# A change to a kernel

A Trainium2 kernel in raw Bass. Each change is traced through the code before it is run; then its result is given, and at the end why.

## The inputs

From the reference program:

~~~python
D_MODEL = 2048
BATCH = 1
SEQ = 256
DEPTH = 1
MEM_LEN = 256
EPS = 1e-6
POOL_WINDOWS = (2, 4, 8, 16)
POOL_GROUP_DIM = D_MODEL // 8
POOL_DIM = POOL_GROUP_DIM * len(POOL_WINDOWS)
HGRN_DK = 128
HGRN_DV = 128
HGRN_HEADS = D_MODEL // 256
HGRN_DIM = HGRN_HEADS * HGRN_DK
MIX_DIM = POOL_DIM + HGRN_DIM
IN_DIM = POOL_DIM + 4 * HGRN_DIM
CHUNK = 64
XATTN_HEADS = 4
XATTN_HEAD_DIM = D_MODEL // XATTN_HEADS
N_GROUPS = 4
EXPERTS_PER_GROUP = 4
N_EXPERTS = N_GROUPS * EXPERTS_PER_GROUP
TOP_K_INNER = 2
D_EXPERT = D_MODEL // 4
DEPTH_2 = 2
GRID_W = 64
D_MIX = D_MODEL
N_MIXERS = 4
D_GROUP = D_MIX // N_MIXERS
HEAD_DIM = 64
N_NA_HEADS = D_GROUP // HEAD_DIM
N_RET_HEADS = D_GROUP // HEAD_DIM
N_FFT_GROUPS = 4
FFT_GROUP_DIM = D_GROUP // N_FFT_GROUPS
NA_KH_MAX = 8
NA_KW = 16
RET_CHUNK = 128
CONV_WIDTH = 31
ROPE_BASE = 10000.0
N_IN_PIECES = 13
D_IN = N_IN_PIECES * D_GROUP
_drawn_inputs = setup_inputs
def setup_inputs(seed=0):
    out = dict(first_inputs(seed))
    for name, value in second_inputs(seed + 1).items():
        if name != "x":
            out[name + "_2"] = value
    return out
def setup_inputs(seed=0):
    import zlib
    import numpy as np
    out = dict(_drawn_inputs(seed))
    spreads = {}
    factors = {'norm_mix': 2.734,
     'pool_scale': 3.293,
     'hgrn_norm': 3.107,
     'norm_xattn': 4.638,
     'norm_mem': 8.0,
     'norm_ffn': 3.586,
     'norm_g_2': 8.0,
     'b_ada_2': 6.231,
     'na_rel_bias_2': 8.0,
     'conv_b_2': 8.0,
     'conv_ln_g_2': 8.0,
     'conv_ln_b_2': 8.0,
     'final_g_2': 5.522}
    for name, (base, spread) in spreads.items():
        noise = np.random.default_rng([zlib.crc32(name.encode()), seed]).standard_normal(out[name].shape)
        drawn = base * np.exp(spread * noise) if base else spread * noise
        out[name] = __import__('jax').numpy.asarray(drawn.astype(out[name].dtype))
    for name, factor in factors.items():
        out[name] = (out[name] * factor).astype(out[name].dtype)
    return out
~~~

## The kernel

This version passes the check below. Parts that the changes do not touch are left out, as marked.

~~~python
from contextlib import ExitStack
import numpy as np
import concourse.bass as bass
from concourse import mybir
F32 = mybir.dt.float32
F16 = mybir.dt.float16
ALU = mybir.AluOpType
ACT = mybir.ActivationFunctionType
AX = mybir.AxisListType
P = 128
T = 256
TT = T // P
D = 2048
KC = D // P
EPS = 1e-6
W_SCALE = 256.0
BLK = 2048
# ... lines 18 to 20 left out
HEADS = 8
# ... lines 22 to 25 left out
X_DH = D // X_HEADS
# ... lines 27 to 33 left out
GRID_W, NA_KW, NA_KH = 64, 16, 8
REL_H, REL_W = 2 * NA_KH - 1, 2 * NA_KW - 1
TAPS = 31
DH = 64
NEG = -1.0e30
def constants():
# ... lines 40 to 44 left out
    norm = 1.0 / np.sqrt(T * P)
    for name, m in (("dft_cos", np.cos(ang) * norm), ("dft_nsin", -np.sin(ang) * norm)):
        out[name] = m.reshape(TT, P, T).transpose(1, 0, 2).reshape(P, TT * T)
    half = DH // 2
# ... lines 49 to 52 left out
    for m in range(P):
        if m % DH < half:
# ... lines 55 to 65 left out
    out["unflip"] = ((p[:, None] // GRID_W == p[None, :] // GRID_W) & (p[:, None] % GRID_W == GRID_W - 1 - p[None, :] % GRID_W)) * DH ** 0.5
    out["causal"] = (p[:, None] % SUB <= np.arange(SUB)[None, :]) * 1.0
    out["prio"] = np.tile(np.arange(4, 0, -1), (P, 1))
    out["pair"] = (p[:, None] // DH == p[None, :] // DH) * 1.0
# ... lines 70 to 73 left out
ROWS = [("norm_mix", 16), ("pool_scale", 8), ("hgrn_lb_logits", 16), ("hgrn_norm", 1), ("norm_xattn", 16),
        ("norm_mem", 16), ("norm_ffn", 16), ("norm_final", 16), ("c_2", 16), ("norm_g_2", 32),
        ("b_ada_2", 96), ("conv_w_2", 248), ("conv_b_2", 8), ("conv_ln_g_2", 8), ("conv_ln_b_2", 8),
        ("final_g_2", 16)]
N_ROWS = sum(n for _, n in ROWS)
ROW_TILES = -(-N_ROWS // P)
STREAM = [("w_in", 40, True), ("pool_w", 1, False), ("w_out", 16, True), ("wk", 16, True), ("wv", 16, True),
          ("wq", 16, True), ("wo", 16, True), ("moe", 12 * N_EXP, True)]
# ... lines 82 to 84 left out
def places():
    out, b, s = {}, 0, 0
    for name, n, split in STREAM:
        out[name] = (b, s, n)
        b, s = b + n, s + n * split
    return out
def bank_uses():
    out, used = {}, [0] * 4
    for name, n, split in STREAM:
# ... lines 94 to 96 left out
        elif split:
# ... lines 98 to 100 left out
def build(nc, A, table, const_at, window_counts, out, dbg=()):
    ctx = ExitStack()
    with ctx:
# ... lines 104 to 106 left out
        def S(name):
            if name not in sems:
                sems[name] = ctx.enter_context(nc.semaphore(name))
            return sems[name]
# ... lines 111 to 120 left out
        XT = sb("XT", [P, KC, T])
# ... lines 122 to 125 left out
        Z = sb("Z", [P, 52, T])
        Y = sb("Y", [P, KC, T])
        W = sb("W", [P, 4 * BLK])
        w0, w1, w2, w3 = (W[:, k * BLK:(k + 1) * BLK] for k in range(4))
        CT = sb("CT", [P, table.shape[1]])
        PR = w3[:, 0:ROW_TILES * P].rearrange("p (a b) -> p a b", b=P)
        PCt = sb("PCt", [P, ROW_TILES, P])
        PC = PCt[:, :, :].rearrange("p a b -> p (a b)")
        ones = sb("ones", [P, P])
        eps = sb("eps", [P, 1])
# ... lines 136 to 141 left out
        SM = sb("SM", [P, 64])
        LG = sb("LG", [P, 96])
        NAS = sb("NAS", [P, 32])
# ... lines 145 to 147 left out
        RO = H[:, BLK:BLK + 2 * T].rearrange("p (c t) -> p c t", t=T)
        GB = ctx.enter_context(nc.psum_tensor("GB", [P, 4, 512], F32))
        MB = ctx.enter_context(nc.psum_tensor("MB", [P, 4, 512], F32))
        def const(name, rows=P):
            at, n = const_at[name]
            return CT[0:rows, at:at + n]
        ident = const("ident")
# ... lines 155 to 158 left out
        def col(name, i=0, n=1):
            return PC[:, row_at[name] + i:row_at[name] + i + n]
# ... lines 161 to 164 left out
        Zn = Z[:, 32:48, :]
# ... lines 166 to 168 left out
        def taken(eng, ph, j, i=0):
            b = at[ph][0] + j
            eng.wait_ge(raw_taken[b % RAW], b // RAW + 1 + i)
        def done(eng, ph, j, i=0):
# ... lines 173 to 177 left out
        LIN = {"w_in": ("w_in", None), "w_out": ("w_out", None), "wk": ("xattn_wk", None), "wv": ("xattn_wv", None),
               "wq": ("xattn_wq", None), "wo": ("xattn_wo", None)}
        for l in range(LAYERS):
            LIN |= {f"z{l}": ("w_in_2", l), f"mix{l}": ("w_out_2", l)}
        AFTER = {}
        names = [n for n, _, _ in STREAM]
        for a, b in zip(names, names[1:] + ["end"]):
            AFTER[a] = b
# ... lines 186 to 195 stand in the diff
                n = int(np.prod(shape[1:]))
                dst = raw[:, b % RAW, 0:n].rearrange("p (c n) -> p c n", n=shape[-1])
                sp.dma_start(dst, src).then_inc(raw_full[b % RAW], 16)
            def linear(ph, pieces=None):
                name, l = LIN[ph]
                w = A[name][l or 0].rearrange("(h c p) n -> h p c n", c=8, p=P)
                before = 0
                for start, end in pieces or [(0, at[ph][2] // 4)]:
                    with sp.Fori(0, end - start) as i:
                        for j in range(4):
                            load(ph, j + 4 * before, w[j % 2][:, :, bass.ds(i * 512 + start * 512 + j // 2 * 256, 256)], [P, 8, 256], i)
                    before += end - start
            linear("w_in")
            load("pool_w", 0, A["pool_w"].rearrange("o g (c p) n -> p (o g c) n", p=P), [P, 8, 256])
            for ph in ("w_out", "wk", "wv", "wq", "wo"):
                linear(ph)
# ... lines 212 to 214 left out
            def load_moe(j, i, src):
                b = at["moe"][0] + j
                sp.wait_ge(raw_taken[b % RAW], b // RAW + 3 * i)
                dst = raw[:, b % RAW, :].rearrange("p (a c n) -> p a c n", a=1, n=src.shape[-1])
                sp.dma_start(dst, src).then_inc(raw_full[b % RAW], 16)
# ... lines 220 to 227 left out
            with sp.Fori(0, N_EXP - 1) as i:
# ... lines 229 to 232 left out
            for l in range(LAYERS):
                linear(f"z{l}", [(EARLY, PIECES), (0, EARLY)])
                load(f"fft{l}", 0, A["w_fft_2"][l].rearrange("(c p) n -> p c n", p=P), [P, 4, 512])
                load(f"pw{l}", 0, A["conv_w_pw_2"][l].rearrange("(c p) n -> p c n", p=P), [P, 4, 512])
                linear(f"mix{l}")
            sp.wait_ge(S("out_rows"), 8)
            sp.dma_start(out.rearrange("o (a p) d -> p (o a) d", p=P),
                         chunks(W[:, 0:2 * BLK]).rearrange("p (a c) t -> p a (c t)", a=TT)).then_inc(S("stored"), 16)
            sp.wait_ge(S("stored"), 16)
        @block.gpsimd
        def _(gp):
            gp.memset(ones[:, :], 1.0).then_inc(S("fills"), 1)
            gp.memset(eps[:, :], EPS).then_inc(S("fills"), 1)
            gp.memset(PR[:, ROW_TILES - 1, :], 0.0).then_inc(S("fills"), 1)
            gp.wait_ge(S("fills"), 3)
            loads = 0
            for name, n in ROWS:
# ... lines 250 to 254 left out
                while r < n:
                    k = min(n - r, P - (a + r) % P)
                    gp.dma_start(PR[(a + r) % P:(a + r) % P + k, (a + r) // P, :], v[r:r + k]).then_inc(S("rows_in"), 16)
                    loads += 1
                    r += k
            assert loads == N_LOADS
# ... lines 261 to 264 left out
            gp.wait_ge(S("cols"), ROW_TILES)
# ... lines 266 to 277 left out
            bias = W[:, 0:2 * BLK].rearrange("p (q h k) -> p q h k", q=TT, k=T)
            mask = const("na_mask")
            for l in range(LAYERS):
                gp.wait_ge(S("hid_free"), 1) if l == 0 else gp.wait_ge(S("na_sc"), HEADS * l)
                rb = A["na_rel_bias_2"]
                for h in range(HEADS):
                    for r in range(T // GRID_W):
                        src = bass.AP(rb.tensor, ((l * HEADS + h) * REL_H + NA_KH - 1 - r) * REL_W + NA_KW - GRID_W,
                                      [[1, GRID_W], [REL_W, T // GRID_W], [1, GRID_W]])
                        q = r * GRID_W % P
                        dst = bias[q:q + GRID_W, r * GRID_W // P, h].rearrange("p (a k) -> p a k", k=GRID_W)
                        gp.dma_start(dst, src).then_inc(S("bias_in"), 16)
                gp.wait_ge(S("bias_in"), 16 * HEADS * (T // GRID_W) * (l + 1))
                gp.wait_ge(S("consts"), 16)
                for q in range(TT):
                    gp.tensor_tensor(bias[:, q], bias[:, q], mask[:, None, :].broadcast_to([P, HEADS, T]), ALU.add).then_inc(S("bias_masked"), 1)
        @block.scalar
        def _(act):
            def split(ph, j, i=0):
                b, s = at[ph][0] + j, at[ph][1] + j
# ... lines 298 to 304 stand in the diff
                                   ACT.Copy, scale=INV).then_inc(bank_free[u], 1)
                def body(i, first):
                    for u in range(2):
                        if not (first and u == 0):
                            split(ph, 2 * u, i)
                            split(ph, 2 * u + 1, i)
                        if z is not None and not (first and u == 0):
                            evict(1 - u, i - 1 + u)
                n = at[ph][2] // 4
                body(0, True)
# ... lines 315 to 326 stand in the diff
                if ph is not None:
                    split(ph, 1)
                act.wait_ge(S("norm_var"), n + 1)
                act.activation(nstd, ssum, ACT.Sqrt).then_inc(S("norm_std"), 1)
            def norm_parts(k):
                for g in range(4):
                    act.wait_ge(S("norm_h"), 4 * k + g + 1)
                    act.activation(xh[:, 4 * g:4 * g + 4, :], Zn[:, 4 * g:4 * g + 4, :], ACT.Copy).then_inc(S("norm_hi"), 1)
# ... lines 335 to 353 stand in the diff
            act.activation(Z[:, 16:24, :], Z[:, 16:24, :], ACT.Sigmoid).then_inc(S("f_sig"), 1)
            act.wait_ge(S("cols"), ROW_TILES)
            act.wait_ge(S("lb_diff"), 1)
            act.activation(SM[:, 8:16], SM[:, 0:8], ACT.Sigmoid).then_inc(S("lb"), 1)
            act.activation(SM[:, 16:24], SM[:, 0:8], ACT.Sigmoid, scale=-1.0).then_inc(S("lb"), 1)
            act.activation(Z[:, 8:16, :], Z[:, 8:16, :], ACT.Silu).then_inc(S("q_silu"), 1)
            act.activation(Z[:, 32:40, :], Z[:, 32:40, :], ACT.Silu).then_inc(S("g_silu"), 1)
            for g in range(4):
                act.wait_ge(S("v_tr"), g + 1)
                act.activation(Z[:, 40 + 2 * g:42 + 2 * g, :].rearrange("p c t -> p (c t)"), MB[:, g, :], ACT.Copy).then_inc(S("v_rows"), 1)
            act.wait_ge(S("k_ready"), 1)
            act.activation(Z[:, 16:24, :], Z[:, 16:24, :], ACT.Ln).then_inc(S("log_f"), 1)
            for c in range(8):
                act.wait_ge(S("pool_mm"), 1)
                act.activation(Y[:, c, :], MB[:, c // 2, c % 2 * T:c % 2 * T + T], ACT.Copy, scale=col("pool_scale", c)).then_inc(S("pool_out"), 1)
            F = Z[:, 16:24, :].rearrange("p h t -> p (h t)")
            EO = Z[:, 48:52, :].rearrange("p h t -> p (h t)")
            Y1 = Y[:, 8:16, :].rearrange("p h t -> p (h t)")
            act.wait_ge(S("exponents"), 3)
            act.activation(w2, F, ACT.Exp).then_inc(S("exp_q"), 1)
            act.wait_ge(S("exp_q"), 1)
            act.activation(F, F, ACT.Exp, scale=-1.0).then_inc(S("exp_k"), 1)
            act.activation(EO, EO, ACT.Exp).then_inc(S("exp_k"), 1)
            act.activation(Y1, Y1, ACT.Exp).then_inc(S("exp_k"), 1)
            act.activation(H0, w1, ACT.Exp).then_inc(S("exp_a"), 1)
            act.wait_ge(S("state_k"), 1)
            for g in range(4):
                act.wait_ge(S("kt_tr"), g + 1)
                act.activation(w0[:, g * 512:g * 512 + 512], MB[:, 2 + g % 2, :], ACT.Copy).then_inc(S("kt_rows"), 1)
            Fh = Z[:, 16:24, :]
            ahead_of("w_out")
            for a in range(TT):
                act.wait_ge(S("o_done"), a + 1)
                act.activation(Fh[:, :, a * P:a * P + P], MB[:, 0:2, :].rearrange("p b (h t) -> p (b h) t", t=P), ACT.Copy).then_inc(S("o_copied"), 1)
# ... lines 388 to 394 stand in the diff
                act.wait_ge(S("x_tr"), 8 + g + 1)
                act.activation(Y[:, g % 4 * 4:g % 4 * 4 + 4, g // 4 * P:g // 4 * P + P],
                               MB[:, g % 4, :].rearrange("p (c t) -> p c t", t=P), ACT.Copy).then_inc(S("x_t"), 1)
# ... lines 398 to 415 stand in the diff
                    act.activation(p[:, h, a, :], MB[:, h % 2, a * T:a * T + T], ACT.Exp, bias=NAS[:, 4 * h + a:4 * h + a + 1],
                                   scale=X_DH ** -0.5, accum_out=NAS[:, 4 * h + 2 + a:4 * h + 3 + a]).then_inc(S("x_exp"), 1)
            for h in range(X_HEADS):
                act.wait_ge(S("x_ptr"), h + 1)
                act.activation(pT[:, h], MB[:, 2, :].rearrange("p (a k) -> p a k", k=T), ACT.Copy).then_inc(S("x_pt"), 1)
                for b in range(2):
                    act.wait_ge(S("x_o"), 2 * h + b + 1)
                    act.activation(Y[:, 4 * h + 2 * b:4 * h + 2 * b + 2, :], MB[:, b, :].rearrange("p (a k) -> p a k", k=T), ACT.Copy).then_inc(S("x_y"), 1)
            act.wait_ge(S("x_y"), 8)
            mix_parts(1, "x_y", 8)
            linear("wo")
            norm_sq(3, XT[:, :, :], ph="moe")
            norm_parts(3)
            for a in range(TT):
                act.wait_ge(S("r_mm"), TT)
                act.activation(RT[:, 20 * a:20 * a + 20], MB[:, 1, 20 * a:20 * a + 20], ACT.Copy).then_inc(S("r_logits"), 1)
            act.wait_ge(S("r_exp_in"), 1)
            act.activation(RT[:, 48:56], RT[:, 48:56], ACT.Exp).then_inc(S("r_exp"), 1)
            act.wait_ge(S("r_exp_in"), 2)
            act.activation(RT[:, 116:118], RT[:, 116:118], ACT.Exp).then_inc(S("r_exp"), 1)
            act.wait_ge(S("r_tr"), 1)
            act.activation(RT[0:16, 136:392], MB[0:16, 1, 0:T], ACT.Copy).then_inc(S("r_t"), 1)
            comb = Y
            for g in range(8):
                act.wait_ge(S("r_bc"), g + 1)
                act.activation(comb[:, 2 * g:2 * g + 2, :], MB[:, 2 + g % 2, :].rearrange("p (a k) -> p a k", k=T), ACT.Copy).then_inc(S("comb"), 1)
            sg = w0[:, 0:1024].rearrange("p (u c t) -> p u c t", u=2, t=T)
            hid = w0[:, 1024:2048].rearrange("p (u c t) -> p u c t", u=2, t=T)
            hh = w2[:, 0:512].bitcast(F16).rearrange("p (c t) -> p c t", t=T)
            def silu(e, u, j, i):
                done(act, "moe", j, i)
                act.activation(sg[:, u], GB[:, 2 * u, :].rearrange("p (c t) -> p c t", t=T), ACT.Silu, scale=INV).then_inc(bank_free[2 * u], 1)
            def hid_hi(e, u):
                act.wait_ge(S("hid"), e * 2 + u + 1)
                act.activation(hh[:, 2 * u:2 * u + 2, :], hid[:, u], ACT.Copy).then_inc(S("hid_hi"), 1)
            for j in range(8):
                if j >= 2:
                    split("moe", j)
# ... lines 454 to 459 left out
            with act.Fori(0, N_EXP - 1) as n:
                e, i = n + 1, n * 3
                for j in range(12):
                    split("moe", 8 + j, i)
# ... lines 464 to 472 left out
            for j in range(4):
                split("moe", 8 + j, 3 * (N_EXP - 1))
                if j == 1:
                    hid_hi(N_EXP - 1, 1)
            norm_sq(4, XT[:, :, :], Y[:, :, :], ph="z0")
            act.wait_ge(S("logits_in"), 32)
            act.wait_ge(S("lg_abs"), 1)
            act.activation(LG[:, 64:96], LG[:, 32:64], ACT.Exp, scale=-1.0).then_inc(S("lg_exp"), 1)
            act.wait_ge(S("lg_u"), 1)
            act.activation(RT[:, 64:96], LG[:, 32:64], ACT.Ln).then_inc(S("lg_ln"), 1)
            for l in range(LAYERS):
                if l:
                    split(f"z{l}", 0)
                act.wait_ge(S("x_ready"), l + 1)
                norm_sq(5 + l, XT[:, :, :])
                if l:
                    split(f"z{l}", 1)
                norm_parts(4 + l)
                ph = f"z{l}"
                def evict(chunk, u, i, j=0):
                    done(act, ph, 2 * u + 1 + j, i)
                    act.activation(Z[:, bass.ds(chunk, 2), :], GB[:, u, :].rearrange("p (c t) -> p c t", t=T),
                                   ACT.Copy, scale=INV).then_inc(bank_free[u], 1)
                def piece(n, i, j, last):
                    if last is not None:
                        split(ph, j, i)
                        split(ph, j + 1, i)
                        evict(last, 1, i, j - 4)
                    split(ph, j + 2, i)
                    split(ph, j + 3, i)
# ... lines 503 to 511 left out
                act.activation(Z[:, 48:52, :], Z[:, 48:52, :], ACT.Silu).then_inc(S("gates"), 1)
# ... lines 513 to 517 left out
                act.activation(ssum, GB[:, 2, 0:T], ACT.Copy, scale=1.0 / 512).then_inc(S("conv_mean"), 1)
                for c in (4, 20, 36):
                    act.activation(Z[:, c:c + 4, :], Z[:, c:c + 4, :], ACT.Silu).then_inc(S("gates"), 1)
                nv = w3[:, 1024:2048].rearrange("p (a n) -> p a n", a=TT)
                rv = w3[:, 0:1024].rearrange("p (a n) -> p a n", a=TT)
                for k, dst in enumerate((nv, rv)):
                    for a in range(TT):
                        act.wait_ge(S("zv_tr"), 4 * l + 2 * k + a + 1)
                        act.activation(dst[:, a, :], MB[:, 2 * k + a, :], ACT.Copy).then_inc(S("zv_rows"), 1)
# ... lines 527 to 529 left out
                for b in range(4):
                    act.wait_ge(S("fft_ch"), 4 * l + b + 1)
                    act.activation(fa[:, b, :], MB[:, b, :], ACT.Copy).then_inc(S("fft_a"), 1)
                act.wait_ge(S("conv_var"), l + 1)
                act.activation(nstd, GB[:, 3, 0:T], ACT.Sqrt, bias=eps[:, :], scale=1.0 / 512).then_inc(S("conv_std"), 1)
                fy = Z[:, 0:4, :]
                for b in range(2):
                    act.wait_ge(S("fft_tok"), 2 * l + b + 1)
                    act.activation(fy[:, 2 * b:2 * b + 2, :], MB[:, b, :].rearrange("p (a k) -> p a k", k=T), ACT.Copy).then_inc(S("fft_y"), 1)
                act.wait_ge(S("conv_n"), 4 * l + 4)
                act.activation(ca, ca, ACT.Silu).then_inc(S("conv_s"), 1)
                def na_exp(h):
                    pr = w2[:, h % 2 * 512:h % 2 * 512 + 512].rearrange("p (a k) -> p a k", k=T)
                    act.wait_ge(S("na_max"), 8 * l + h + 1)
                    for a in range(TT):
                        act.activation(pr[:, a, :], MB[:, h % 2, a * T:a * T + T], ACT.Exp, scale=DH ** -0.5, bias=NAS[:, 4 * (h % 2) + a:4 * (h % 2) + a + 1],
                                       accum_out=NAS[:, 4 * (h % 2) + 2 + a:4 * (h % 2) + 3 + a]).then_inc(S("na_exp"), 1)
                ahead_of(f"mix{l}")
                na_exp(0)
                for h in range(HEADS):
                    dt = Z[:, 40 + h % 2 * 2:42 + h % 2 * 2, :]
                    act.wait_ge(S("decay_e"), 8 * l + h + 1)
                    act.activation(dt, dt, ACT.Exp).then_inc(S("decay"), 1)
# ... lines 553 to 555 left out
                    act.wait_ge(S("na_ptr"), 8 * l + h + 1)
                    act.activation(pt, MB[:, 2, :], ACT.Copy).then_inc(S("na_pt"), 1)
                def mixed_hi(g, n):
                    act.wait_ge(S("mixed"), 4 * l + n)
                    act.activation(xh[:, 4 * g:4 * g + 4, :], Y[:, 4 * g:4 * g + 4, :], ACT.Copy).then_inc(S("mix_hi"), 1)
                act.wait_ge(S("ret_o"), 4 * l + 4)
# ... lines 562 to 569 stand in the diff
                linear(f"mix{l}")
            norm_sq(7, XT[:, :, :])
            for g in range(8):
                act.wait_ge(S("out_tr"), g + 1)
                act.activation(W[:, g * 512:g * 512 + 512], MB[:, g % 4, :], ACT.Copy).then_inc(S("out_rows"), 1)
        @block.vector
        def _(dve):
            steps = [0]
            def link(ins, wait=True):
                steps[0] += 1
                ins.then_inc(S("dve_step"), 1)
                if wait:
                    dve.wait_ge(S("dve_step"), steps[0])
            def split(ph, j, i=0):
                b, s = at[ph][0] + j, at[ph][1] + j
                dve.wait_ge(hi_done, s + 1 + 4 * i)
                dve.scalar_tensor_tensor(w_lo[:, s % SPL, :], raw[:, b % RAW, :], W_SCALE, w_hi[:, s % SPL, :],
                                         ALU.mult, ALU.subtract).then_inc(raw_taken[b % RAW], 1)
            def linear(ph, add=False, gate=None):
                def evict(u, i):
                    done(dve, ph, 2 * u + 1, i)
                    if gate is None:
                        x = XT[:, bass.ds(i * 4 + 2 * u, 2), :]
                        dve.scalar_tensor_tensor(x, GB[:, u, :].rearrange("p (c t) -> p c t", t=T), INV, x,
                                                 ALU.mult, ALU.add).then_inc(bank_free[u], 1)
                        return
                    for k in range(2):
                        x = XT[:, bass.ds(i * 4 + 2 * u + k, 1), :]
                        ins = dve.scalar_tensor_tensor(x, GB[:, u:u + 1, k * T:k * T + T], gate[:, bass.ds(i * 4 + 2 * u + k, 1)], x,
                                                       ALU.mult, ALU.add)
                    ins.then_inc(bank_free[u], 1)
                def body(i, first):
                    for u in range(2):
                        if not (first and u == 0):
                            split(ph, 2 * u, i)
                            split(ph, 2 * u + 1, i)
                        if add and not (first and u == 0):
                            evict(1 - u, i - 1 + u)
                n = at[ph][2] // 4
                body(0, True)
                with dve.Fori(1, n) as i:
# ... lines 611 to 621 stand in the diff
            def norm(n, src, gain, parts=None, dst=None, shift=None, squares=Zn, ph=None):
                if ph is not None:
                    split(ph, 0)
                dve.wait_ge(S("norm_sq"), n + 1)
                dve.tensor_reduce(ssum, squares.rearrange("p c t -> p t c"), AX.X, ALU.add).then_inc(S("norm_sum"), 1)
                dve.wait_ge(S("norm_ms"), n + 1)
# ... lines 628 to 633 stand in the diff
                        ins = dve.scalar_tensor_tensor(dst[:, c, :], src[:, c, :], gain(c), rstd, ALU.mult, ALU.mult)
                        if shift is not None:
                            link(ins)
                            ins = dve.tensor_scalar(dst[:, c, :], dst[:, c, :], shift(c), None, ALU.add)
                    ins.then_inc(S("norm_h" if parts is not None else f"norm_out{n}"), 1)
                def lo(g):
                    dve.wait_ge(S("norm_hi"), 4 * parts + g + 1)
                    dve.tensor_tensor(xl[:, 4 * g:4 * g + 4, :], Zn[:, 4 * g:4 * g + 4, :], xh[:, 4 * g:4 * g + 4, :],
                                      ALU.subtract).then_inc(S("norm_lo"), 1)
                for g in range(4):
                    apply(g)
                    if parts is not None and g:
                        lo(g - 1)
                    if ph is not None and g == 1:
                        split(ph, 1)
                if parts is not None:
                    lo(3)
# ... lines 651 to 659 stand in the diff
            dve.wait_ge(S("counts_in"), 16)
            u = Z[:, 0:8, :]
            src, sums = u, []
            for k in range(4):
                dst = chunks((w0, w1)[k % 2])
                d = 1 << k
                link(dve.tensor_copy(dst[:, 2 * k:, 0:d], src[:, 2 * k:, 0:d]), wait=False)
                link(dve.tensor_tensor(dst[:, 2 * k:, d:], src[:, 2 * k:, d:], src[:, 2 * k:, 0:T - d], ALU.add))
                sums.append(dst[:, 2 * k:2 * k + 2, :])
                src = dst
# ... lines 670 to 674 left out
            F = Fh.rearrange("p h t -> p (h t)")
# ... lines 676 to 678 left out
            for h in range(HEADS):
                link(dve.tensor_scalar(Fh[:, h, :], Fh[:, h, :], SM[:, 16 + h:17 + h], SM[:, 8 + h:9 + h], ALU.mult, ALU.add), wait=h == HEADS - 1)
            dve.wait_ge(S("pooled"), 4)
            dve.tensor_scalar(w0, F, -1.0, 1.0, ALU.mult, ALU.add).then_inc(S("k_ready"), 1)
# ... lines 683 to 685 left out
            src = by_chunk(F)
            for k in range(5):
                dst = by_chunk(w1 if k % 2 == 0 else F)
                d = 1 << k
                link(dve.tensor_copy(dst[:, :, 0:d], src[:, :, 0:d]), wait=False)
                link(dve.tensor_tensor(dst[:, :, d:], src[:, :, d:], src[:, :, 0:SUB - d], ALU.add))
                src = dst
            a = by_chunk(w1)
            ah = w1.rearrange("p (g s) -> p g s", s=HALF)
            EO = Z[:, 48:52, :].rearrange("p h t -> p (h t)").rearrange("p (g s) -> p g s", s=HALF)
# ... lines 696 to 703 left out
            kk = by_chunk(w0)
# ... lines 705 to 714 left out
            dve.tensor_tensor(Y1, Y1, w0, ALU.mult).then_inc(S("state_k"), 1)
# ... lines 716 to 729 left out
            tmp = EO.rearrange("p g s -> p (g s)").rearrange("p (h v) -> p h v", v=P)
            dve.wait_ge(S("exp_a"), 1)
            for c in range(NCH - 1):
                kv = MB[:, 2:4, :].rearrange("p b (h v) -> p (b h) v", v=P)
                if c:
                    last = dec[:, :, c * SUB + SUB - 1:c * SUB + SUB]
                    dve.wait_ge(S("state"), c)
                    link(dve.tensor_tensor(tmp, st[:, c % 2], last.broadcast_to([P, HEADS, P]), ALU.mult))
                dve.wait_ge(S("kv"), c + 1)
                if c:
                    dve.tensor_tensor(st[:, (c + 1) % 2], tmp, kv, ALU.add).then_inc(S("state"), 1)
                else:
                    dve.tensor_copy(st[:, 1], kv).then_inc(S("state"), 1)
            ahead_of("w_out")
            R = Z[:, 24:32, :].rearrange("p h t -> p (h t)")
# ... lines 745 to 752 stand in the diff
            dve.wait_ge(S("pool_out"), 8)
            dve.tensor_tensor(Y1, Y1, Z[:, 32:40, :].rearrange("p h t -> p (h t)"), ALU.mult).then_inc(S("hgrn_y"), 1)
            mix_parts(0)
            linear("w_out", add=True)
            norm(1, Y, lambda c: col("norm_mem", c), parts=1, ph="wk")
            linear("wk")
            ahead_of("wv")
            linear("wv")
            norm(2, XT, lambda c: col("norm_xattn", c), parts=2, ph="wq")
            linear("wq")
            ahead_of("wo")
            p = w2.rearrange("p (b a k) -> p b a k", b=4, k=T)
            for h in range(X_HEADS):
# ... lines 766 to 771 left out
                link(dve.reciprocal(s, s))
# ... lines 773 to 775 left out
            linear("wo", add=True)
            norm(3, XT, lambda c: col("norm_ffn", c), parts=3, ph="moe")
# ... lines 778 to 799 left out
            link(dve.reciprocal(pg, ssm))
# ... lines 801 to 810 left out
            link(dve.reciprocal(wa, den))
# ... lines 812 to 818 left out
            sg = w0[:, 0:1024].rearrange("p (u c t) -> p u c t", u=2, t=T)
            hid = w0[:, 1024:2048].rearrange("p (u c t) -> p u c t", u=2, t=T)
# ... lines 821 to 824 left out
            dve.wait_ge(S("c_silu"), 1)
            dve.wait_ge(S("norm_lo"), 16)
            dve.wait_ge(S("r_mm"), TT)
            def modulate(e, q, first):
# ... lines 829 to 831 left out
                if first:
                    dve.tensor_scalar(sums, w, SM[:, 24:25], None, ALU.mult).then_inc(ada_used[q % 2], 1)
                    return
                dve.wait_ge(ada_used[q % 2], n - (N_SUMS // 2 - 1))
                dve.scalar_tensor_tensor(sums, w, SM[:, bass.ds(e + 24, 1)], sums, ALU.mult, ALU.add).then_inc(ada_used[q % 2], 1)
            base = uses["moe"]
            def lo(j, i):
                split("moe", j, i)
# ... lines 840 to 853 left out
            def add(d, j, i):
                done(dve, "moe", j + d, i)
                for q in range(2):
                    c, b = 4 * d + 2 * q, (2 * d + q + 2) % 4
                    dve.scalar_tensor_tensor(XT[:, c:c + 2, :], GB[:, b, :].rearrange("p (c t) -> p c t", t=T), INV, XT[:, c:c + 2, :],
# ... lines 859 to 900 left out
            norm(4, XT, lambda c: col("norm_final", c), dst=XT, squares=Y, ph="z0")
# ... lines 902 to 911 left out
            link(dve.reciprocal(um, um))
# ... lines 913 to 919 left out
            for l in range(LAYERS):
                read_out(dve, f"z{l}")
                if l == 0:
                    dve.wait_ge(S("ada"), LAYERS)
                    link(dve.tensor_tensor(MOD[:, :, :].rearrange("p l c -> p (l c)"), MB[:, 1, 0:LAYERS * 3 * KC], col("b_ada_2", 0, LAYERS * 3 * KC), ALU.add))
                link(dve.scalar_tensor_tensor(GAIN[:, :], MOD[:, l, KC:2 * KC], 1.0, col("norm_g_2", KC * l, KC), ALU.add, ALU.mult))
                link(dve.tensor_scalar(MOD[:, l, 2 * KC:], MOD[:, l, 2 * KC:], INV, None, ALU.mult))
                dve.sem_inc(S("x_ready"), 1)
                norm(5 + l, XT, lambda c: GAIN[:, c:c + 1], parts=4 + l, shift=lambda c: MOD[:, l, c:c + 1], ph=f"z{l}" if l else None)
                ph = f"z{l}"
                late = 4 * (PIECES - EARLY)
                split(ph, 2)
                split(ph, 3)
                with dve.Fori(1, PIECES - EARLY + 1) as i:
                    for j in range(4):
                        split(ph, j, i)
# ... lines 936 to 943 left out
                for c in range(4):
                    dve.tensor_scalar(ca[:, c, :], CU[:, c, 0:T], col("conv_w_2", l * TAPS * 4 + c), col("conv_b_2", 4 * l + c),
                                      ALU.mult, ALU.add).then_inc(S("tap"), 1)
                def tap(c, k, tail=False):
                    dve.wait_ge(S("tap"), k * 4 + (n_taps + c - 3))
                    x, w = (CU[:, c, k:k + T], col("conv_w_2", (l * TAPS + k) * 4 + c)) if tail else tap_at(c, k)
                    dve.scalar_tensor_tensor(ca[:, c, :], x, w, ca[:, c, :], ALU.mult, ALU.add).then_inc(S("tap"), 1)
                with dve.Fori(0, EARLY - 1) as i:
                    for j in range(4):
                        split(ph, late + 4 + j, i)
# ... lines 954 to 964 left out
                def rotary(c):
                    tmp = RO[:, c % 2, :]
                    dve.wait_ge(S("rot"), 8 * l + c + 1)
                    link(dve.tensor_tensor(tmp, GB[:, c % 2, 0:T], sin, ALU.mult))
                    link(dve.tensor_tensor(Z[:, 24 + c, :], Z[:, 24 + c, :], cos, ALU.mult))
                    dve.tensor_tensor(Z[:, 24 + c, :], Z[:, 24 + c, :], tmp, ALU.add).then_inc(S("rotated"), 1)
# ... lines 971 to 974 left out
                link(dve.reciprocal(rstd, nstd))
                link(dve.tensor_tensor(ca, ca, rstd[:, None, :].broadcast_to([P, 4, T]), ALU.mult))
                for c in range(4):
                    dve.tensor_scalar(ca[:, c, :], ca[:, c, :], col("conv_ln_g_2", 4 * l + c), col("conv_ln_b_2", 4 * l + c), ALU.mult, ALU.add).then_inc(S("conv_n"), 1)
# ... lines 979 to 989 left out
                def na_max(h):
# ... lines 991 to 993 left out
                    dve.tensor_scalar(m, m, -(DH ** -0.5), None, ALU.mult).then_inc(S("na_max"), 1)
                ahead, behind = const("ahead"), const("behind")
                ahead_of(f"mix{l}")
                na_max(0)
                for h in range(HEADS):
# ... lines 999 to 1009 left out
                    link(dve.reciprocal(s, s))
# ... lines 1011 to 1018 left out
                    dve.wait_ge(S("ret_sc"), 8 * l + h + 1)
                    dve.scalar_tensor_tensor(pw, MB[:, 3, :], DH ** -0.5, dt, ALU.mult, ALU.mult).then_inc(S("ret_p"), 1)
                ret_copy(3)
                na_gate(3)
                dve.wait_ge(S("na_y"), 4 * l + 4)
                dve.sem_inc(S("mixed"), 1)
                def mixed_lo(g, n):
# ... lines 1026 to 1034 stand in the diff
                mixed_lo(1, 3)
                mixed_lo(2, 4)
                linear(f"mix{l}", add=True, gate=MOD[:, l, 2 * KC:])
            norm(7, XT, lambda c: col("final_g_2", c))
        @block.tensor
        def _(pe):
            def product(ph, j, i, b, kc, k0, cols, uses_b, xs, start, stop):
# ... lines 1042 to 1045 left out
                for q, n in enumerate(cols):
                    o = GB[:, b, q * T:q * T + T]
                    for k in range(kc):
                        w, v = hi[:, k, n * P:n * P + P], lo[:, k, n * P:n * P + P]
                        first = start and q == 0 and k == 0
                        pe.matmul(o, w, x_hi[:, k0 + k, :], start=first, stop=False, skip_group_check=True)
# ... lines 1052 to 1054 left out
            def linear(ph, parts):
                def body(i, first):
                    for j in range(4):
                        s = at[ph][1] + j
                        if first and j < 2 and parts is not None:
                            pe.wait_ge(S(parts[0]), parts[1] + 2 * j + 2)
                        taken(pe, ph, j, i)
                        if j % 2 == 0:
                            pe.wait_ge(bank_free[j // 2], uses[ph][j // 2] + i)
                        last = product(ph, j, i, j // 2, 8, j % 2 * 8, (0, 1), None, (xh, xl), j % 2 == 0, j % 2 == 1)
                        last.then_inc(block_done[s % SPL], 1)
                body(0, True)
                with pe.Fori(1, at[ph][2] // 4) as i:
                    body(i, False)
# ... lines 1069 to 1080 stand in the diff
                    for k in range(4):
                        c = g % 4 * 4 + k
# ... lines 1083 to 1092 stand in the diff
                for k in range(4):
                    h = g % 2 * 4 + k
                    ins = pe.transpose(MB[:, g, k * P:k * P + P], Z[:, 24 + h, g // 2 * P:g // 2 * P + P], ident)
                ins.then_inc(S("v_tr"), 1)
            b = at["pool_w"][0]
            pe.wait_ge(raw_full[b % RAW], 16 * (b // RAW + 1))
# ... lines 1099 to 1126 left out
            for g in range(4):
                if g >= 2:
                    pe.wait_ge(S("kt_rows"), g - 1)
                for k in range(4):
                    h = g % 2 * 4 + k
                    ins = pe.transpose(MB[:, 2 + g % 2, k * P:k * P + P], Y[:, 8 + h, g // 2 * P:g // 2 * P + P], ident)
                ins.then_inc(S("kt_tr"), 1)
            V = Z[:, 40:48, :].rearrange("p c t -> p (c t)").rearrange("p (a h v) -> p a h v", a=TT, v=P)
            Kt = w0.rearrange("p (a h d) -> p a h d", a=TT, d=P)
# ... lines 1136 to 1166 left out
            linear("w_out", None)
            pe.wait_ge(S("mem_in"), 16)
            pe.wait_ge(S("o_std"), 1)
            turn(rows, "x_tr", "x_t", lambda g: (S("o_std"), 1) if g < 4 else (S("x_t"), 8 + g - 3))
            norm(1)
            linear("wk", ("norm_lo", 4))
            linear("wv", None)
            norm(2)
            linear("wq", ("norm_lo", 8))
            read_out(pe, "wo")
            K, V, Q = Z[:, 0:16, :], Z[:, 16:32, :], Z[:, 32:48, :]
            pe.wait_ge(S("norm_std"), 3)
            for g in range(8):
                if g >= 2:
                    pe.wait_ge(S("xv_rows"), g - 1)
                for k in range(4):
                    ins = pe.transpose(MB[:, 2 + g % 2, k * P:k * P + P], V[:, g % 4 * 4 + k, g // 4 * P:g // 4 * P + P], ident)
# ... lines 1184 to 1196 left out
            for h in range(X_HEADS):
# ... lines 1198 to 1200 left out
                for k in range(TT):
                    for a in range(TT):
                        ins = pe.transpose(MB[:, 2, k * T + a * P:k * T + a * P + P], p[:, h, a, k * P:k * P + P], ident)
# ... lines 1204 to 1216 left out
            linear("wo", None)
            norm(3)
            pe.wait_ge(S("norm_h"), 16)
            pe.wait_ge(S("router_in"), 32)
            for a in range(TT):
                for c in range(KC):
                    ins = pe.matmul(MB[:, 1, 20 * a:20 * a + 20], Zn[:, c, a * P:a * P + P], RW[:, c, :], start=a == 0 and c == 0, stop=c == KC - 1, skip_group_check=True)
# ... lines 1224 to 1226 left out
            for a in range(TT):
                ins = pe.transpose(MB[0:16, 1, a * P:a * P + P], CMB[:, 16 * a:16 * a + 16], ident)
# ... lines 1229 to 1278 left out
            for l in range(LAYERS):
# ... lines 1280 to 1344 left out
                bias = W[:, 0:2 * BLK].rearrange("p (q h k) -> p q h k", q=TT, k=T)
# ... lines 1346 to 1418 left out
N_LOADS = row_loads()
# ... lines 1420 to 1424 left out
def lay_out(inputs, nc):
# ... lines 1426 to 1435 left out
    table = nc.dram_tensor("table", arrays["table"].shape, F32, kind="ExternalInput").ap()
    window_counts = nc.dram_tensor("window_counts", arrays["window_counts"].shape, F32, kind="ExternalInput").ap()
# ... lines 1438 to 1447 left out
~~~

## The check

Each version is built for the chip and then run in the instruction-level simulator with its race detector on. The run must end, and the outputs must be finite and agree with the reference within bounds. A version can fail by a data race, a semaphore race, a deadlock, NaN or inf, wrong values, a read of memory that it has not written, or a refusal by the build. The simulator fills memory that was never written with NaN and refuses most reads of bytes that still belong to an earlier tile.

## Change 1, to the kernel above

~~~diff
--- before.py
+++ after.py
@@ -186,10 +186,11 @@
         block = ctx.enter_context(nc.Block())
         @block.sync
         def _(sp):
-            sp.dma_start(CT[:, :], table).then_inc(S("consts"), 16)
-            sp.dma_start(Z[:, 48:52, :].rearrange("p c t -> p (c t)"), window_counts).then_inc(S("counts_in"), 16)
+            sp.dma_start(CT[:, 0:P], table[:, 0:P]).then_inc(S("ident_in"), 16)
             sp.dma_start(chunks(W[:, 0:2 * BLK]).rearrange("p (a c) t -> p a (c t)", a=TT),
                          A["x"].rearrange("o (a p) d -> p (o a) d", p=P)).then_inc(S("x_in"), 16)
+            sp.dma_start(CT[:, P:], table[:, P:]).then_inc(S("consts"), 16)
+            sp.dma_start(Z[:, 48:52, :].rearrange("p c t -> p (c t)"), window_counts).then_inc(S("counts_in"), 16)
             def load(ph, j, src, shape, i=0):
                 b = at[ph][0] + j
                 sp.wait_ge(raw_taken[b % RAW], b // RAW + i)
@@ -298,7 +299,7 @@
                 act.wait_ge(raw_full[b % RAW], 16 * (b // RAW + 1) + 16 * i)
                 act.wait_ge(block_done[s % SPL], s // SPL + 2 * i)
                 act.activation(w_hi[:, s % SPL, :], raw[:, b % RAW, :], ACT.Copy, scale=W_SCALE).then_inc(hi_done, 1)
-            def linear(ph, z=None):
+            def linear(ph, z=None, then=None):
                 def evict(u, i):
                     done(act, ph, 2 * u + 1, i)
                     act.activation(Z[:, bass.ds(i * 4 + z + 2 * u, 2), :], GB[:, u, :].rearrange("p (c t) -> p c t", t=T),
@@ -315,12 +316,14 @@
                 with act.Fori(1, n) as i:
                     body(i, False)
                 if z is not None:
+                    if then is not None:
+                        split(then, 0)
                     evict(1, n - 1)
             def ahead_of(ph):
                 split(ph, 0)
                 split(ph, 1)
-            def norm_sq(n, src, squares=Zn, ph=None):
-                if ph is not None:
+            def norm_sq(n, src, squares=Zn, ph=None, first=0):
+                if ph is not None and first == 0:
                     split(ph, 0)
                 read_out(act, before.get(n, "w_in"))
                 act.activation(squares, src, ACT.Square).then_inc(S("norm_sq"), 1)
@@ -335,19 +338,18 @@
             def mix_parts(k, name, n):
                 act.wait_ge(S(name), n)
                 act.activation(xh, Y[:, :, :], ACT.Copy).then_inc(S("mix_hi"), 1)
-            for g in range(ROW_TILES):
-                act.wait_ge(S("rows_t"), g + 1)
-                act.activation(PCt[:, g, :], MB[:, g % 4, 0:P], ACT.Copy).then_inc(S("cols"), 1)
-            act.wait_ge(S("cols"), ROW_TILES)
-            act.activation(SM[:, 24:40], col("c_2", 0, 16), ACT.Silu).then_inc(S("c_silu"), 1)
             for g in range(8):
                 act.wait_ge(S("x_tr"), g + 1)
                 act.activation(XT[:, g % 4 * 4:g % 4 * 4 + 4, g // 4 * P:g // 4 * P + P],
                                MB[:, g % 4, :].rearrange("p (c t) -> p c t", t=P), ACT.Copy).then_inc(S("x_t"), 1)
             act.wait_ge(S("x_t"), 8)
-            act.wait_ge(S("fills"), 2)
             before = {2: "wk", 3: "moe", 4: "z0", 6: "z1", 7: "end"}
             norm_sq(0, XT[:, :, :], ph="w_in")
+            for g in range(ROW_TILES):
+                act.wait_ge(S("rows_t"), g + 1)
+                act.activation(PCt[:, g, :], MB[:, 1 + g % 3, 0:P], ACT.Copy).then_inc(S("cols"), 1)
+            act.wait_ge(S("cols"), ROW_TILES)
+            act.activation(SM[:, 24:40], col("c_2", 0, 16), ACT.Silu).then_inc(S("c_silu"), 1)
             norm_parts(0)
             linear("w_in", 0)
             read_out(act, "pool_w")
@@ -388,7 +390,9 @@
             act.wait_ge(S("o_copied"), TT)
             act.activation(Z[:, 0:8, :], Fh, ACT.Square).then_inc(S("o_sq"), 1)
             act.wait_ge(S("o_var"), 1)
-            act.activation(Z[:, 24:32, :], Z[:, 0:8, :], ACT.Sqrt).then_inc(S("o_std"), 1)
+            act.activation(Z[:, 24:32, :], Z[:, 0:8, :], ACT.Ln).then_inc(S("o_std"), 1)
+            act.wait_ge(S("o_std"), 1)
+            act.activation(w0, Z[:, 24:32, :].rearrange("p h t -> p (h t)"), ACT.Exp, scale=-0.5).then_inc(S("o_std"), 1)
             mix_parts(0, "hgrn_y", 1)
             linear("w_out")
             for g in range(8):
@@ -398,18 +402,18 @@
             act.wait_ge(S("x_t"), 16)
             norm_sq(1, Y[:, :, :], ph="wk")
             norm_parts(1)
-            linear("wk", 0)
-            ahead_of("wv")
-            linear("wv", 16)
-            norm_sq(2, XT[:, :, :], ph="wq")
+            linear("wk", 0, then="wv")
+            split("wv", 1)
+            linear("wv", 16, then="wq")
+            norm_sq(2, XT[:, :, :], ph="wq", first=1)
             norm_parts(2)
-            linear("wq", 32)
+            linear("wq", 32, then="wo")
             p = w2.rearrange("p (b a k) -> p b a k", b=4, k=T)
             pT = w3.rearrange("p (b a k) -> p b a k", b=4, k=T)
             for g in range(8):
                 act.wait_ge(S("xv_tr"), g + 1)
                 act.activation(W[:, g * 512:g * 512 + 512], MB[:, 2 + g % 2, :], ACT.Copy).then_inc(S("xv_rows"), 1)
-            ahead_of("wo")
+            split("wo", 1)
             for h in range(X_HEADS):
                 act.wait_ge(S("x_max"), h + 1)
                 for a in range(TT):
@@ -562,8 +566,10 @@
                 act.activation(Z[:, 8:12, :], Z[:, 28:32, :], ACT.Square).then_inc(S("ret_sq"), 1)
                 mixed_hi(0, 1)
                 act.wait_ge(S("ret_ms"), l + 1)
-                act.activation(Z[:, 8:12, :].rearrange("p c t -> p (c t)"), MB[:, 0:2, :].rearrange("p b n -> p (b n)"), ACT.Sqrt,
-                               bias=eps[:, :], scale=1.0 / DH).then_inc(S("ret_std"), 1)
+                ms = MB[:, 0:2, :].rearrange("p b (a k) -> p (b a) k", k=T)
+                act.activation(Z[:, 8:12, :], ms, ACT.Ln, bias=eps[:, :], scale=1.0 / DH).then_inc(S("ret_std"), 1)
+                act.wait_ge(S("ret_std"), 2 * l + 1)
+                act.activation(Z[:, 8:12, :], Z[:, 8:12, :], ACT.Exp, scale=-0.5).then_inc(S("ret_std"), 1)
                 mixed_hi(3, 2)
                 mixed_hi(1, 3)
                 mixed_hi(2, 4)
@@ -611,11 +617,13 @@
                     body(i, False)
                 if add:
                     evict(1, n - 1)
+            def newton(r, tmp, v):
+                link(dve.tensor_tensor(tmp, r, r, ALU.mult))
+                link(dve.scalar_tensor_tensor(tmp, tmp, -0.5, v, ALU.mult, ALU.mult))
+                link(dve.scalar_tensor_tensor(r, tmp, 1.5, r, ALU.add, ALU.mult))
             def inverse_root(r, root, v):
                 link(dve.reciprocal(r, root))
-                link(dve.tensor_tensor(root, r, r, ALU.mult))
-                link(dve.scalar_tensor_tensor(root, root, -0.5, v, ALU.mult, ALU.mult))
-                link(dve.scalar_tensor_tensor(r, root, 1.5, r, ALU.add, ALU.mult))
+                newton(r, root, v)
             def ahead_of(ph):
                 split(ph, 0)
                 split(ph, 1)
@@ -628,6 +636,8 @@
                 dve.tensor_scalar(ssum, MB[:, 0, 0:T], 1.0 / D, EPS, ALU.mult, ALU.add).then_inc(S("norm_var"), 1)
                 dve.wait_ge(S("norm_std"), n + 1)
                 inverse_root(rstd, nstd, ssum)
+                if n == 0:
+                    dve.wait_ge(S("cols"), ROW_TILES)
                 dst = Zn if dst is None else dst
                 def apply(g):
                     for c in range(4 * g, 4 * g + 4):
@@ -651,9 +661,9 @@
             def mix_parts(k):
                 dve.wait_ge(S("mix_hi"), k + 1)
                 dve.tensor_tensor(xl, Y[:, :, :], xh, ALU.subtract).then_inc(S("mix_lo"), 1)
+            norm(0, XT, lambda c: col("norm_mix", c), parts=0, ph="w_in")
             dve.wait_ge(S("cols"), ROW_TILES)
             dve.tensor_tensor(SM[:, 0:8], col("hgrn_lb_logits", 0, 8), col("hgrn_lb_logits", 8, 8), ALU.subtract).then_inc(S("lb_diff"), 1)
-            norm(0, XT, lambda c: col("norm_mix", c), parts=0, ph="w_in")
             linear("w_in")
             read_out(dve, "pool_w")
             dve.wait_ge(S("consts"), 16)
@@ -745,8 +755,8 @@
             VAR = Z[:, 0:8, :].rearrange("p h t -> p (h t)")
             dve.wait_ge(S("o_ms"), 1)
             dve.tensor_scalar(VAR, MB[:, :, :].rearrange("p b n -> p (b n)"), 1.0 / P, EPS, ALU.mult, ALU.add).then_inc(S("o_var"), 1)
-            dve.wait_ge(S("o_std"), 1)
-            inverse_root(w0, R, VAR)
+            dve.wait_ge(S("o_std"), 2)
+            newton(w0, R, VAR)
             R = w0
             link(dve.scalar_tensor_tensor(Y1, F, col("hgrn_norm"), R, ALU.mult, ALU.mult))
             dve.wait_ge(S("g_silu"), 1)
@@ -1026,9 +1036,10 @@
                     dve.wait_ge(S("mix_hi"), 2 + 4 * l + n)
                     dve.tensor_tensor(xl[:, 4 * g:4 * g + 4, :], Y[:, 4 * g:4 * g + 4, :], xh[:, 4 * g:4 * g + 4, :], ALU.subtract).then_inc(S("mix_lo"), 1)
                 mixed_lo(0, 1)
-                r = Z[:, 8:12, :]
-                dve.wait_ge(S("ret_std"), l + 1)
-                link(dve.reciprocal(r, r))
+                r, var = Z[:, 8:12, :], Z[:, 40:44, :]
+                dve.wait_ge(S("ret_std"), 2 * l + 2)
+                link(dve.tensor_scalar(var, MB[:, 0:2, :].rearrange("p b (a k) -> p (b a) k", k=T), 1.0 / DH, EPS, ALU.mult, ALU.add))
+                newton(r, Z[:, 44:48, :], var)
                 link(dve.tensor_tensor(Y[:, 8:12, :], Z[:, 28:32, :], r, ALU.mult))
                 dve.tensor_tensor(Y[:, 8:12, :], Y[:, 8:12, :], Z[:, 36:40, :], ALU.mult).then_inc(S("mixed"), 1)
                 mixed_lo(3, 2)
@@ -1069,12 +1080,6 @@
             def norm(n):
                 pe.wait_ge(S("norm_sum"), n + 1)
                 pe.matmul(MB[:, 0, 0:T], ones[:, :], ssum, start=True, stop=True).then_inc(S("norm_ms"), 1)
-            pe.wait_ge(S("consts"), 16)
-            pe.wait_ge(S("rows_in"), 16 * N_LOADS)
-            for g in range(ROW_TILES):
-                if g >= 4:
-                    pe.wait_ge(S("cols"), g - 3)
-                pe.transpose(MB[:, g % 4, 0:P], PR[:, g, :], ident).then_inc(S("rows_t"), 1)
             def turn(src, ready, copied, before):
                 for g in range(8):
                     pe.wait_ge(*before(g))
@@ -1083,10 +1088,17 @@
                         ins = pe.transpose(MB[:, g % 4, k * P:k * P + P], src[:, g // 4, c * P:c * P + P], ident)
                     ins.then_inc(S(ready), 1)
             rows = W[:, 0:2 * BLK].rearrange("p (a d) -> p a d", a=TT)
+            pe.wait_ge(S("ident_in"), 16)
             pe.wait_ge(S("x_in"), 16)
-            turn(rows, "x_tr", "x_t", lambda g: (S("cols"), ROW_TILES) if g < 4 else (S("x_t"), g - 3))
-            pe.wait_ge(S("fills"), 2)
+            turn(rows, "x_tr", "x_t", lambda g: (S("ident_in"), 16) if g < 4 else (S("x_t"), g - 3))
+            pe.wait_ge(S("fills"), 1)
             norm(0)
+            pe.wait_ge(S("x_t"), 8)
+            pe.wait_ge(S("rows_in"), 16 * N_LOADS)
+            for g in range(ROW_TILES):
+                if g >= 3:
+                    pe.wait_ge(S("cols"), g - 2)
+                pe.transpose(MB[:, 1 + g % 3, 0:P], PR[:, g, :], ident).then_inc(S("rows_t"), 1)
             linear("w_in", ("norm_lo", 0))
             read_out(pe, "pool_w")
             for g in range(4):
~~~

### Trace

1. The hunks, in order.
   - sync: CT is loaded in two parts, columns 0:P (`ident_in`) and P: (`consts`). `window_counts` now comes after x.
   - act `linear`: `then` splits block 0 of the next phase before the final evict.
   - `norm_sq`: `first` can skip that split.
   - act start: x copies and `norm_sq(0)` precede the rows copies, which use banks 1+g%3. The `fills` 2 wait is gone.
   - `o_std`: Ln then Exp into w0, two increments.
   - wv/wq/wo: block 0 splits move.
   - ret: Ln/Exp on Z[8:12], two `ret_std` increments per layer.
   - dve: `newton`, a `cols` wait in norm 0, `lb_diff` after the norm, waits `o_std` 2 and `ret_std` 2l+2, new scratch Z[40:48], new read of MB[0:2].
   - pe: x turn first, then `norm(0)`, then rows. The `consts` wait is gone and `fills` is 1.

2. Is the identity in place before the first transpose? PE waits `ident_in` 16, which covers CT[:, 0:P]. That covers `const("ident")` only if ident sits at column 0. The lines giving `const_at` are left out, so the printed code neither confirms nor denies this.

3. Who orders the rest of CT for PE now? The removed waits include `consts` 16 and the early position of `rows_in`; `rows_in` returns before the rows transposes. DVE keeps `dve.wait_ge(S("consts"), 16)` after `read_out(dve, "pool_w")`. The printed PE work before that point (x turn, rows, w_in, v_tr) reads only ident. Later PE stages consume DVE products such as `state_k`, issued after that wait. GpSimd waits `consts` itself before the mask. The reads of other constants on PE are in left-out lines, far downstream.

4. Row tiles: the row counts sum to 537, so ROW_TILES = 5. PE g=0,1,2 write banks 1,2,3. g=3 writes bank 1 after `cols` >= 1, and g=4 writes bank 2 after `cols` >= 2. These are the copies of tiles 0 and 1, the former users. The x turn used banks 0..3, and `x_t` 8 is waited before the rows. Bank 0 holds the norm sum that DVE reads; rows never touch it. Bank sharing is clean.

5. `norm(0)` writes MB bank 0, last read by the x copy g=4. The chain `x_t` 8, `norm_sq`, `norm_sum`, PE matmul orders it. v_tr later writes banks 0..3: PE has waited `norm_lo`, which follows DVE's `cols` 5 wait and its read of bank 0. Both readers are finished.

6. Does the new order deadlock? Act: x copies, split, square, wait `norm_var`, Sqrt, then rows. DVE: sum, var, root, then wait `cols` 5. PE: after `norm(0)`, waits `x_t` 8 and `rows_in`, which GpSimd produces with no dependence on the others. Act gets `rows_t`, raises `cols` to 5, DVE issues `norm_h`, and act reaches `norm_parts(0)`. No cycle.

7. `fills`: PE waits 1 for ones; three memsets increment it. Each Q7 core runs the memsets in order and an instruction completes when all eight cores have, as the Trainium skill's GPSIMD reference states, so the first increment belongs to ones. Act dropped its wait, yet reads eps in `conv_std` and ret. Act waits `rows_t`, PE waited `rows_in`, and GpSimd issued those DMAs after `fills` 3. eps is ordered. The PR zero fill has the same chain. PR in w3 and x in W[:, 0:4096] do not overlap.

8. DVE gain columns: norm 0 reads `col("norm_mix")` only after the inserted `cols` wait. `lb_diff` waits again. Act's `c_silu` waits `cols` 5. All have a producer before the read.

9. Early splits. The i-terms (raw +i, block +2i per four blocks) imply RAW = 4 and SPL = 2. `split("wv", 0)` needs the block two earlier, wk's last j=2. PE needs for it bank_free[1] of trip n-2, evicted in act's `body(n-1)` before `split` 2 and 3, and DVE's low parts, which need no evict in wk. So that block finishes without `evict(1, n-1)`. Block wv 0's raw slot needs DVE's take of wk's last j=0, also free. The same holds for wq 0 and wo 0. The order of `hi_done` stays 0 then 1: `first=1` skips the duplicate in `norm_sq(2)`, `split(ph, 1)` remains, and `split("wv", 1)` and `split("wo", 1)` follow. xh is rewritten in `norm_parts(2)` only after the final evict's `done`. Counts agree.

10. `o_std`: act writes Ln to Z[24:32], waits 1, then Exp to w0 (2048 columns; 8 x 256 match). Could PE still be reading Kt in w0? Act waited `o_var`, DVE waited `o_ms` from PE after its products, so w0 is free. DVE waits 2, and `newton(w0, R, VAR)` overwrites R only after Exp has read it. VAR in Z[0:8] is intact. PE waits `o_std` 1 before reusing MB; DVE's only MB read ended at `o_var`, so 1 still suffices. The memory load into W must wait for DVE's last read of w0. That line is left out, but w0 carried R until the same DVE instruction before.

11. Arithmetic: tmp = r², then -0.5·tmp·v, then (tmp+1.5)·r. That is the Newton step. exp(-0.5 ln v) is the inverse root, and v >= EPS in both uses.

12. `ret_std`: l=0 gives 1, 2 and l=1 gives 3, 4; act waits 2l+1 and DVE 2l+2. Act's Ln overwrites the squares in Z[8:12] after `ret_ms`, so PE has read them. DVE's new read of MB[0:2] follows act's read, so the two engines do not share a bank at one time. PE's later printed MB writes depend on DVE products after this point; `mix` uses GB. Operands are PSUM fp32 in, SBUF out, one PSUM input: legal.

13. Scratch Z[40:44] was `dt`. Last user h=7 feeds `ret_p`, and `ret_std` comes after `ret_o` 4l+4, so reads are over. Does Z[44:48] hold live data, such as `ca` or `pw`? If it is `pw`, PE's reads end by `ret_o`. If `ca` lived there and were consumed later, values would break; the definition is left out. The next layer's act writes to Z[40:48] wait `x_ready`, after DVE.

14. Window counts into Z[48:52]: w_in evicts cover Z[0:40] and squares Z[32:48]. DVE waits `counts_in` before use, so the later DMA is harmless.

15. Weighing: every printed chain closes. The riskiest new accesses are DVE's second read of MB[0:2], closed by the `ret_std` 2l+2 wait, and scratch Z[44:48], whose earlier owner is unseen. The column of ident is the other unseen point. With no fault in the printed lines, the forecast is a pass.

Verdict before the run: it passes the check (chance of passing: 86 in 100).

### Result

The version passed the check.

## Why change 1 passed

A near version deadlocked:

~~~text
DeadlockException: Deadlock detected!
simulate(): machine quiescent with 28 timeline(s) still parked — deadlock:
  core 0 I-11282: parked on SemWait { wait: SyncWait { sync_type: semaphore, id: 105, ant_name: Some("raw_taken1"), wait_mode: sem_ge_reg, wait_value: None, wait_reg: Some("SP_SP_linear_fori_56_i_snap_59") }, receive_overhead_ns: 0 }
  core 0 I-2184: parked on SemWait { wait: SyncWait { sync_type: semaphore, id: 225, ant_name: Some("norm_ms"), wait_mode: sem_ge_imm, wait_value: Some(1), wait_reg: None }, receive_overhead_ns: 7 }
[cut]
~~~

From that version to this one:

~~~diff
--- before.py
+++ after.py
@@ -1092,4 +1092,6 @@
             pe.wait_ge(S("x_in"), 16)
             turn(rows, "x_tr", "x_t", lambda g: (S("ident_in"), 16) if g < 4 else (S("x_t"), g - 3))
+            pe.wait_ge(S("fills"), 1)
+            norm(0)
             pe.wait_ge(S("x_t"), 8)
             pe.wait_ge(S("rows_in"), 16 * N_LOADS)
@@ -1098,6 +1100,4 @@
                     pe.wait_ge(S("cols"), g - 2)
                 pe.transpose(MB[:, 1 + g % 3, 0:P], PR[:, g, :], ident).then_inc(S("rows_t"), 1)
-            pe.wait_ge(S("fills"), 1)
-            norm(0)
             linear("w_in", ("norm_lo", 0))
             read_out(pe, "pool_w")
~~~

The risk was the order on PE at the start. Row tiles now pass through three banks, `MB[:, 1 + g % 3, 0:P]`, and from g = 3 PE waits `pe.wait_ge(S("cols"), g - 2)`. With 537 rows there are 5 tiles, so g = 3 and g = 4 need `cols` 1 and 2. Act raises `cols` only after `norm_sq(0, ...)`, which waits `norm_var`. DVE raises `norm_var` only after `norm_ms`, and PE raises that in `norm(0)`.

In the passing version `norm(0)` stands before the row loop, so the sum is produced without any `cols` wait. DVE's added `cols` wait comes later, after `norm_std`, when act is already free to copy row tiles.

The near version put `pe.wait_ge(S("fills"), 1)` and `norm(0)` after that loop. PE then waited at g = 3 for `cols` >= 1, act for `norm_var`, and DVE for `norm_ms` >= 1. The message prints the `norm_ms` wait with value 1. The `raw_taken1` wait, from SP's `linear` loop, is likely downstream: weight blocks are no longer consumed. The PE and act waits are likely among the entries cut. The rule comes from the code: each engine's in-order stream holds everything behind a blocked wait.

The trace in hindsight. The forecast was right. Step 6 decided it: it walked act, DVE and PE from `norm(0)` to `cols` 5 and found no cycle, though it did not name placing `norm(0)` before the row loop as the line to protect. Step 15 called the second read of `MB[0:2]` and the scratch `Z[44:48]` riskiest, while the near run points to the startup order. Steps 2, 3, 10 and 13 leaned on left-out lines: the column of `ident`, PE's later constants, the memory load into `W`, and the owner of `Z[44:48]`. The pass settles these for the simulator's check only; a run on a chip is not run.

To carry over. When a startup reorder puts one engine's buffer copies behind a reduction, check that the engine producing that reduction issues it before its first wait on those copies.
